# A change to a kernel

A Trainium2 kernel in raw Bass. Each change is traced through the code before it is run; then its result is given, and at the end why.

## The inputs

From the reference program:

~~~python
D_MODEL = 1024
BATCH = 1
SEQ = 1024
DEPTH = 1
DEC_BATCH = 8
DEC_SEQ = 8
PAST_LEN = 512
PAGE_SIZE = 128
DA_HEADS = 4
DA_HD = 64
DA_VD = 2 * DA_HD
DA_WIDTH = DA_HEADS * DA_VD
DA_QK = DA_HEADS * 2 * DA_HD
RW_HEADS = 8
RW_HD = 64
RW_WIDTH = RW_HEADS * RW_HD
RW_W_RANK = 64
RW_A_RANK = 64
RW_G_RANK = 128
RW_PROJ = 3 * RW_WIDTH + RW_W_RANK + RW_A_RANK + RW_G_RANK
RW_GN_EPS = 64e-5
MIX_WIDTH = DA_WIDTH + RW_WIDTH
IN_PROJ = 2 * DA_QK + DA_WIDTH + RW_PROJ
PEER_HEADS = 8
PEER_NKEYS = 128
PEER_EXPERTS = PEER_NKEYS * PEER_NKEYS
PEER_KD = 128
PEER_TOPK = 16
PEER_CHUNK = 128
ROPE_THETA = 10000.0
Q_BLOCK = 128
NORM_EPS = 1e-6
NEG_INF = -1e30
kernel_name = 'hybrid_diffattn_rwkv7_peer_step'
~~~

The reference program's inputs, by name, type and shape:

~~~text
x_prompt: float32 [1, 1024, 1024]
x_sample: float32 [8, 8, 1024]
cache_k: float32 [1, 40, 128, 4, 128]
cache_v: float32 [1, 40, 128, 4, 128]
state_wkv: float32 [1, 8, 8, 64, 64]
state_shift: float32 [1, 8, 1792]
page_table: int32 [8, 4]
attn_norm: float32 [1, 1024]
w_in: float32 [1, 1024, 3328]
w_out: float32 [1, 1024, 1024]
da_lambda_q1: float32 [1, 64]
da_lambda_k1: float32 [1, 64]
da_lambda_q2: float32 [1, 64]
da_lambda_k2: float32 [1, 64]
da_subln: float32 [1, 128]
rw_mu: float32 [1, 1792]
rw_w0: float32 [1, 512]
rw_w_up: float32 [1, 64, 512]
rw_a0: float32 [1, 512]
rw_a_up: float32 [1, 64, 512]
rw_g_up: float32 [1, 128, 512]
rw_k_k: float32 [1, 512]
rw_k_a: float32 [1, 512]
rw_r_k: float32 [1, 8, 64]
rw_ln_w: float32 [1, 512]
rw_ln_b: float32 [1, 512]
ffn_norm: float32 [1, 1024]
peer_wq: float32 [1, 1024, 2048]
peer_sub_keys: float32 [1, 8, 2, 128, 128]
peer_u: float32 [1, 16384, 1024]
peer_v: float32 [1, 16384, 1024]
final_norm: float32 [1024]
~~~

## The kernel

This version passes the check below. Parts that the changes do not touch are left out, as marked.

~~~python
from contextlib import ExitStack
import numpy as np
import concourse.bass as bass
from concourse import mybir
F32 = mybir.dt.float32
U32 = mybir.dt.uint32
I32 = mybir.dt.int32
ALU = mybir.AluOpType
ACT = mybir.ActivationFunctionType
AX_X = mybir.AxisListType.X
P = 128
D = 1024
# ... lines 13 to 23 left out
HD = 64
# ... lines 25 to 36 left out
PH = 8
NK = 128
TOPK = 16
# ... lines 40 to 78 left out
LAST = NT - 1
# ... lines 80 to 82 left out
NJ = P // 8
QUART = D // 4
PER = NJ * PH
# ... lines 86 to 112 left out
ACT_LAG, SUM_LAG = 2, 3
# ... lines 114 to 135 left out
def pulls():
    plan = []
    for t, items in enumerate(DURING):
        costs = costs_of(items)
        total, spent, i = sum(costs), 0.0, 0
        length = PER if t < len(DURING) - 1 else PER + LAST_OP_BY
# ... lines 142 to 148 left out
    return plan + [0] * (LAST * PER - len(plan))
# ... lines 150 to 156 left out
def peer(nc, T):
# ... lines 158 to 170 left out
    def begin(t):
        return min(t * PER, TOTAL)
# ... lines 173 to 176 left out
    def run(slot, stage):
# ... lines 178 to 188 left out
        for n in range(TOTAL):
            t, k = n // PER, n % PER
# ... lines 191 to 221 left out
    with ExitStack() as ctx:
# ... lines 223 to 249 left out
        part = m.sb("part", [P, 2, 2, TOPK], U32)
# ... lines 251 to 282 left out
        with ExitStack() as early:
# ... lines 284 to 289 left out
            ip_turn = e.sb("turn", [P, 2, 512])
# ... lines 291 to 419 left out
        psO = m.ps("psO", [P, 4, QUART])
# ... lines 421 to 431 left out
        f = sems("fg", """hn_in y_in gy_in pick_ready hnR_done hnR_ready gl_ready dotted gelu_done Z_ready v_used out_taken
# ... lines 433 to 465 left out
        def _(sp):
# ... lines 467 to 477 left out
            def project(tiles):
# ... lines 479 to 494 left out
                for u in range(NG * len(tiles) + 1):
# ... lines 496 to 503 left out
                    if u:
# ... lines 505 to 511 left out
                        else:
                            sp.wait_ge(ip["copied"], copied_of(g_ + 1))
                            at_ = slice((n - NV) * IG, (n - NV) * IG + cn)
# ... lines 515 to 655 left out
                        sp.wait_ge(op["summed"], 2 * t + 2)
                        load_wk(0)
                        load_wk(1)
                    if k == 15:
                        sp.wait_ge(op["added"], t + 1)
                        sp.dma_start(T["h"][rows(t, R), :], op_h[0:R]).then_inc(op["h_stored"], 16)
                    if k == 17:
                        sp.wait_ge(op["hn_ready"], t + 1)
                        sp.dma_start(hn_rows[rows(t, R), :], op_hn[0:R]).then_inc(op["hn_stored"], 16)
                    if k in (21, 24):
                        sp.wait_ge(op["scores_done"], NC * t + (k - 18) // 3)
                        load_wk((k - 21) // 3 + 2)
                    if k == 25 and t < LAST:
                        sp.wait_ge(op["hn_turned"], 2 * t + 2)
                        sp.wait_ge(op["h_stored"], 16 * (t + 1))
                        sp.wait_ge(op["hn_stored"], 16 * (t + 1))
                        load_p(t + 1)
                    yield
            def topk(t):
                for _ in range(TOPK_STEPS):
                    yield
            def load_hn(t):
                R = rows_of(t)
                sp.wait_ge(op["hn_stored"], 16 * (t + 1))
                if t:
                    sp.wait_ge(f["hnR_done"], 2 * NJ * t)
                sp.dma_start(hn[0:R, :], hn_rows[rows(t, R), :]).then_inc(f["hn_in"], 16)
            def load_gy(t):
                sp.wait_ge(c["gate_turned"], t + 1)
                for x in range(4):
                    sp.dma_start(gy[32 * x:32 * x + 32, :],
                                 T["final_norm"][x * QUART:(x + 1) * QUART].partition_broadcast(32)).then_inc(f["gy_in"], 16)
            def load_y(t):
                n = 4 if t < LAST else 2
                sp.wait_ge(op["h_stored"], 16 * (t + 1))
                for x, src in enumerate(quarters(T["h"], t)):
                    sp.dma_start(y[32 * x:32 * x + 32, 0:n, :], src).then_inc(f["y_in"], 16)
            def store_y(t):
                n = 4 if t < LAST else 2
                sp.wait_ge(f["y_ready"], t + 1)
                for x, dst in enumerate(quarters(T["y_all"], t)):
                    sp.dma_start(dst, y[32 * x:32 * x + 32, 0:n, :]).then_inc(f["y_stored"], 16)
            def slot(n):
                t, k = n // PER, n % PER
                if n == 0:
                    project_stored(passes[-1])
                    for i in range(2):
                        sp.wait_ge(wk_stored[i], 16 * PH)
                    load_hn(0)
# ... lines 705 to 711 stand in the diff
                    load_y(t)
                if t < LAST and k == 118:
                    load_hn(t + 1)
            run(slot, {"ip": project, "wk": fold_keys, "tm": mix_in_time, "at": attend, "op": project_out, "topk": topk})
            store_y(LAST)
            sp.wait_ge(f["y_stored"], 64 * NT)
            sp.wait_ge(s["state_stored"], 32)
        @block.gpsimd
        def _(pool):
            nc.gpsimd.memset(eps[:, 0:1], EPS).then_inc(set_up, 1)
            nc.gpsimd.memset(eps[:, 1:2], GN_EPS).then_inc(set_up, 1)
            nc.gpsimd.memset(Z[:], 0.0).then_inc(set_up, 1)
            nc.gpsimd.memset(Sp[:], 0.0).then_inc(set_up, 1)
            nc.gpsimd.memset(state[:], 0.0).then_inc(set_up, 1)
            nc.gpsimd.memset(wa_0[:], 0.0).then_inc(set_up, 1)
            nc.gpsimd.memset(ones[:], 1.0).then_inc(set_up, 1)
            def project(tiles):
                for _ in range(steps_of(("ip", tiles))):
                    yield
            def fold_keys(_):
                for _ in range(WK_STEPS):
                    yield
            def mix_in_time(t):
                for _ in TM_LABELS:
                    yield
            def project_out(t):
                for _ in range(OP_STEPS):
                    yield
            def attend(t):
                if t < LAST:
                    for _ in range(AT_STEPS):
                        yield
                    return
                def pages_of(dst, src, sem, b):
                    for n in range(NPAGE):
                        pool.indirect_dma_start(dst[b % 2][:, n, :], None, T[src], bass.IndirectOffsetOnAxis(
                            ap=pidx[:, b * NPAGE + n:b * NPAGE + n + 1], axis=0)).then_inc(sem[b % 2], 16)
                for k in range(SB_LEAD):
                    if k == SB_LEAD - 1:
                        pool.wait_ge(at["pidx_ready"], 1)
                        pool.wait_ge(s["state_stored"], 32)
                        for b in range(2):
                            pages_of(kp, "cache_k", kp_in, b)
                            pages_of(vp, "cache_v", vp_in, b)
                    yield
                for k in range(SB_STEPS * (SB - 1) + SB_LONG):
                    for b in range(SB):
                        if k - SB_STEPS * b == 9 and b + 2 < SB:
                            pool.wait_ge(at["kp_turned"], 2 * b + 2)
# ... lines 761 to 770 left out
            def slot(n):
# ... lines 772 to 778 left out
                if n == begin(t):
                    pool.wait_ge(c["idx_ready"], t + 1)
                if n >= NBUF:
                    pool.wait_ge(f["v_used"], n - NBUF + 1)
# ... lines 783 to 786 left out
        def _(pe):
# ... lines 788 to 854 left out
            def from_state(n, pr, cp, bank, smp):
# ... lines 856 to 859 left out
                for i in range(2):
                    hp = slice(64 * i, 64 * i + 64)
# ... lines 862 to 865 left out
            def mix_in_time(t):
                if t == 0:
                    pe.wait_ge(tm_const_in, 16 * TM_CONSTS_IN)
                for t in (t,):
                    R, smp = rows_of(t), int(t == LAST)
                    G = 1 if smp else 2
                    NL = SLEVELS if smp else LEVELS
                    for k in TM_LABELS:
# ... lines 874 to 878 left out
                        if k == 10:
                            pe.wait_ge(s["act_part"], NA * t + LO_COPIED)
                            for n in range(2):
                                half = slice(64 * n, 64 * n + 64)
# ... lines 883 to 906 left out
                        if k in (22, 23):
                            n = k - 22
                            pe.wait_ge(s["copied"], 4 * t + 4)
                            for h in range(RH):
                                hp = slice(64 * (h % 2), 64 * (h % 2) + 64)
                                for cc in range(G):
                                    tok = slice(cc * CH, (cc + 1) * CH)
# ... lines 914 to 917 left out
                        if k == 25:
                            pe.wait_ge(s["ml_ready"], LEVELS * t + 1)
                            pe.wait_ge(s["masked"], 2 * t + 2)
                            square(0, R, G, eye, s["x_done"])
                        lv = (k - 27) // 4 + 1
                        if 27 <= k < 47 and lv < NL:
                            if (k - 27) % 4 == 0:
                                pe.wait_ge(s["t_ready"], LEVELS * t + lv)
                                pe.wait_ge(s["ml_ready"], LEVELS * t + lv + 1)
                                square(lv, R, G, Tn, s["x_done"])
                            if (k - 27) % 4 == 2:
                                pe.wait_ge(s["x_copied"], (LEVELS - 1) * t + lv)
                                for h in range(RH):
                                    for cc in range(G):
                                        cp, bank, col = slice(cc * CH, (cc + 1) * CH), h // 4, h % 4 * CH
# ... lines 933 to 939 left out
                        if 48 <= k < 48 + 6 * G:
                            u = 2 * t + cc
                            cp = slice(cc * CH, (cc + 1) * CH)
# ... lines 943 to 959 left out
                            if kc == 4:
# ... lines 961 to 963 left out
                                for h in range(RH):
                                    if h % 2 == 0:
                                        from_state(1, h // 2, cp, 1, smp)
                                    hc = slice(h * CH, (h + 1) * CH)
# ... lines 968 to 972 left out
                                if not smp:
                                    for h in range(RH):
                                        hp = slice(64 * (h % 2), 64 * (h % 2) + 64)
                                        hc = slice(h * CH, (h + 1) * CH)
# ... lines 977 to 980 left out
                        if smp and k in (55, 57, 59, 61):
                            part, n = (k - 55) // 4, (k - 55) // 2 % 2
                            cp = slice(0, CH)
                            pe.wait_ge(s["big_ready"], (k - 55) // 2 + 1)
                            pe.wait_ge(s["y_centered"], t + 1)
                            for h in range(4 * part, 4 * part + 4):
                                hp = slice(64 * (h % 2), 64 * (h % 2) + 64)
# ... lines 988 to 992 left out
            def square(lv, R, G, right, done):
                for h in range(RH):
                    for cc in range(G):
                        cp = slice(cc * CH, (cc + 1) * CH)
# ... lines 997 to 1000 left out
            def attend(t):
# ... lines 1002 to 1004 left out
                for t in (t,):
                    n = (t + 1) * P
                    for k in range(AT_STEPS):
# ... lines 1008 to 1016 left out
                        if 7 <= k < 39:
                            if kh == 0:
                                pe.wait_ge(at["copied"], 2 * t + 2)
                                pe.wait_ge(at["o_copied"], u)
                                for cc in range(2):
                                    part = slice(cc * HD, (cc + 1) * HD)
                                    for k0 in range(0, n, 512):
                                        kn = min(512, n - k0)
                                        last = nc.tensor.matmul(B[:, 2 * cc + k0 // 512, 0:kn], qT[part, h, :],
                                                                kT[part, h, k0:k0 + kn], start=True, stop=True)
# ... lines 1027 to 1126 left out
                        if n0 == 6:
                            last.then_inc(op["summed"], 1)
                    if k == 17:
                        pe.wait_ge(op["hn_ready"], t + 1)
                        for n in range(KD):
                            last = nc.tensor.transpose(B[:, n // 4, n % 4 * P:n % 4 * P + R], op_hn[0:R, n * P:(n + 1) * P],
                                                       ident[0:R, 0:R])
                            if n % 4 == 3:
                                last.then_inc(op["hn_turned"], 1)
                    if 19 <= k < 19 + 3 * NC and (k - 19) % 3 < 2:
                        n_, q_ = (k - 19) // 3, (k - 19) % 3
                        if q_ == 0:
                            pe.wait_ge(op["hnT"], 2 * t + 2)
                            pe.wait_ge(wk_in[n_ % 2], 16 * (2 * t + n_ // 2 + 1))
                        for n in range(4 * q_, 4 * q_ + 4):
                            last = nc.tensor.matmul(B[0:R, n_, :], mix[:].rearrange("p (k t) -> p k t", k=KD)[:, n, 0:R],
                                                    wkr[:, n_ % 2, :, n, :], start=(n == 0), stop=(n == KD - 1))
                        if q_ == 1:
                            last.then_inc(op["scores_done"], 1)
                    yield
            def topk(t):
                for k in range(TOPK_STEPS):
                    if k == TOPK_STEPS - 3:
                        pe.wait_ge(c["idxE_ready"], t + 1)
                        pe.wait_ge(f["y_root"], max(t - 1, 0))
                        for h in range(PH):
                            last = nc.tensor.matmul(psW[:, h * NJ:(h + 1) * NJ], spread[:, h].rearrange("p i k -> p (i k)"),
                                                    by8[:], start=True, stop=True)
                        last.then_inc(c["idx_turned"], 1)
                    if k == TOPK_STEPS - 2:
                        pe.wait_ge(c["idx_ready"], t + 1)
                        pe.wait_ge(c["gateE_ready"], t + 1)
                        for h in range(PH):
                            last = nc.tensor.matmul(psW[:, PER + h * NJ:PER + (h + 1) * NJ],
                                                    spread[:, h].rearrange("p i k -> p (i k)"), by8[:], start=True, stop=True)
                        last.then_inc(c["gate_turned"], 1)
                    yield
            def repeat_hn(g_, half):
                t, j, _ = slots[g_ * PH]
                if half == 0:
                    pe.wait_ge(f["hn_in"], 16 * (t + 1))
                    pe.wait_ge(f["pick_ready"], g_ + 1)
                pe.wait_ge(f["hnR_ready"], 2 * g_ + half)
                nc.tensor.matmul(psH[:], pick[:].rearrange("p i k -> p (i k)"),
                                 hn[:, half * 512:(half + 1) * 512], start=True, stop=True).then_inc(f["hnR_done"], 1)
            def sum_y(t):
                pe.wait_ge(f["y_squared"], 4 * (t + 1))
                pe.wait_ge(c["gate_ready"], min(t + 2, NT))
                nc.tensor.matmul(psW[:, 0:4], mod32[:].rearrange("p x r -> p (x r)"), st[:, 4:8],
# ... lines 1176 to 1185 stand in the diff
                                            start=(turn == 0 and h == 0), stop=False, skip_group_check=True)
                last.then_inc(f["v_used"], 1)
            def slot(n):
                t, j, h = slots[n]
                if n == 0:
                    repeat_hn(0, 0)
                    repeat_hn(0, 1)
                if h in (2, 5) and n - h + PH < TOTAL:
# ... lines 1194 to 1200 stand in the diff
                v_sum(n)
            sum_y(LAST)
        @block.scalar
        def _(act):
            act.wait_ge(set_up, 7)
            def project(tiles):
                base = units_before(tiles)
                for i, t in enumerate(tiles):
                    yield
                    act.wait_ge(ip_x_in[t % 2], 16 * (t // 2 + 1))
                    if i == 0 and base:
                        act.wait_ge(ip["rotated"], rotated_of(base))
                    nc.scalar.activation(ip_turn[:].rearrange("p a b -> p (a b)"), ip_xs[t % 2], ACT.Square, accum_out=ip_r[:, 0, t:t + 1]
                                         ).then_inc(ip["summed"], 1)
                    act.wait_ge(ip["summed"], t + 1)
                    nc.scalar.activation(ip_r[:, 1, t:t + 1], ip_r[:, 0, t:t + 1], ACT.Sqrt, bias=eps[:, 0:1],
                                         scale=1.0 / D).then_inc(ip["squared"], 1)
                    yield
                    yield
                for u in range(NG * len(tiles) + 1):
                    if u:
                        g_ = base + u - 1
                        t, n = ip_units[g_]
                        if n >= NQ:
                            act.wait_ge(ip["done"], g_ + 1)
                            act.wait_ge(ip_stored[g_ % 2], stored_of(g_, g_ % 2))
                            act.wait_ge(ip["scaled"], t + 1)
                            nc.scalar.activation(ip_o[:, g_ % 2, 0, 0:cols_of(n)], ipB[:, g_ % 3, 0:cols_of(n)], ACT.Copy,
                                                 scale=ip_r[:, 2, t:t + 1]).then_inc(ip["copied"], 1)
                    if base == 0 and u == NG:
                        act.wait_ge(at["lam_dots"], 1)
                        nc.scalar.activation(lam[:, 0:2], lam[:, 2:4], ACT.Exp).then_inc(at["lam_exp"], 1)
                    yield
                    yield
            def fold_keys(_):
                for k in range(WK_STEPS):
                    u = k - 1
                    if 0 <= u < len(wk_units) and wk_units[u][2] == 0:
                        what, c_, _ = wk_units[u]
                        act.wait_ge(wk["done"], u + 1)
                        if what == "T":
                            nc.scalar.activation(wqT[:, c_ % 2, 0:512], ipB[:, u % 3, :], ACT.Copy).then_inc(wk_out[0], 1)
                        else:
                            act.wait_ge(wk_stored[c_ % 2], 16 * (c_ // 2))
                            nc.scalar.activation(wkc[:, c_ % 2, 0:4, :], ipB[:, u % 3, :].rearrange("p (k n) -> p k n", k=4),
                                                 ACT.Copy).then_inc(wk_out[0], 1)
                    yield
            def mix_in_time(t):
                for t in (t,):
                    R, smp = rows_of(t), int(t == LAST)
                    G = 1 if smp else 2
                    NL = SLEVELS if smp else LEVELS
                    for k in TM_LABELS:
# ... lines 1254 to 1301 left out
                        if 48 <= k < 48 + 6 * G:
                            u = 2 * t + cc
                            cp = slice(cc * CH, (cc + 1) * CH)
# ... lines 1305 to 1381 left out
                        square(LAST, SROWS)
                    if k == 2:
                        root(LAST, SROWS)
                    yield
            def project_out(t):
                R = rows_of(t)
                for k in range(OP_STEPS):
                    if k == 5:
                        for half in range(2):
                            act.wait_ge(op["turned"], 2 * t + half + 1)
                            nc.scalar.activation(op_mT[:, 4 * half:4 * half + 4, 0:R],
                                                 B[:, half, :].rearrange("p (k t) -> p k t", k=4)[:, :, 0:R],
                                                 ACT.Copy).then_inc(op["copied"], 1)
                    if k == 15:
                        act.wait_ge(op["added"], t + 1)
                        nc.scalar.activation(op_hn[0:R], op_h[0:R], ACT.Square, accum_out=st[0:R, 16:17]
                                             ).then_inc(op["squared"], 1)
                        act.wait_ge(op["squared"], t + 1)
                        nc.scalar.activation(st[0:R, 17:18], st[0:R, 16:17], ACT.Sqrt, bias=eps[0:R, 0:1],
                                             scale=1.0 / D).then_inc(op["root"], 1)
                    if k == 18:
                        for half in range(2):
                            act.wait_ge(op["hn_turned"], 2 * t + half + 1)
                            nc.scalar.activation(mix[:].rearrange("p (k t) -> p k t", k=KD)[:, 4 * half:4 * half + 4, 0:R],
                                                 B[:, half, :].rearrange("p (k t) -> p k t", k=4)[:, :, 0:R],
                                                 ACT.Copy).then_inc(op["hnT"], 1)
                    if k >= 21 and k % 3 == 0 and (k - 21) // 3 < NC:
                        n_ = (k - 21) // 3
                        act.wait_ge(op["scores_done"], NC * t + n_ + 1)
                        if t:
                            act.wait_ge(c["sc_read"], PH * (t - 1) + 2 * n_ + 2)
                        nc.scalar.activation(scores[0:R, 2 * n_:2 * n_ + 2, :].rearrange("p h n -> p (h n)"), B[0:R, n_, :],
                                             ACT.Copy).then_inc(op["sc_copied"], 1)
                    yield
            def topk(t):
                for k in range(TOPK_STEPS):
                    if k == TOPK_STEPS - 5:
                        act.wait_ge(c["below_ready"], t + 1)
                        nc.scalar.activation(best[:], best[:], ACT.Exp).then_inc(c["exp_done"], 1)
                    yield
            def make_pick(g_):
                j = slots[g_ * PH][1]
                act.wait_ge(f["hnR_done"], 2 * g_)
                nc.scalar.activation(pick[:], ident[:, 8 * j:8 * j + 8].unsqueeze(2).broadcast_to([P, 8, TOPK]),
                                     ACT.Copy).then_inc(f["pick_ready"], 1)
            def repeat_hn(g_, half):
                act.wait_ge(f["hnR_done"], 2 * g_ + half + 1)
                if g_ >= 2 and half == 0:
                    act.wait_ge(f["dotted"], (g_ - 1) * PH)
# ... lines 1431 to 1437 stand in the diff
                                         ).then_inc(f["y_squared"], 1)
            def root_y(t):
                act.wait_ge(f["y_summed"], t + 1)
                nc.scalar.activation(st[:, 8:12], psW[:, 0:4], ACT.Sqrt, bias=eps[:, 0:1],
                                     scale=1.0 / D).then_inc(f["y_root"], 1)
            def gate(n):
                col, h = n % NBUF, slots[n][2]
                act.wait_ge(f["dotted"], n + 1)
                nc.scalar.activation(gelu[:, col:col + 1], dot[:, col:col + 1], ACT.Gelu_apprx_tanh).then_inc(f["gelu_done"], 1)
                if h == 0:
                    act.wait_ge(f["gl_ready"], n // PH + 1)
                act.wait_ge(f["gelu_done"], n + 1)
                if n >= NZ:
                    act.wait_ge(f["v_used"], n - NZ + 1)
                nc.scalar.activation(Z[:, n % NZ, 24:32], gl[:, n // PH % 2, h, :], ACT.Copy,
                                     scale=gelu[:, col:col + 1]).then_inc(f["Z_ready"], 1)
            def slot(n):
                t, j, h = slots[n]
                if n == 0:
                    act.wait_ge(const_in, 16 * CONSTS_IN)
                    make_pick(0)
                    repeat_hn(0, 0)
                    repeat_hn(0, 1)
                if n - h + PH < TOTAL:
                    if h == 0:
                        make_pick(n // PH + 1)
                    if h in (4, 7):
# ... lines 1465 to 1473 stand in the diff
            for n in range(TOTAL - ACT_LAG, TOTAL):
                gate(n)
            norm_y(LAST)
            root_y(LAST)
        @block.vector
        def _(dve):
            dve.wait_ge(set_up, 7)
            dve.wait_ge(first_in, 16 * FIRST_IN)
            chain = Chain(dve, dve_chain)
            def constants():
                dve.wait_ge(const_in, 16 * CONSTS_IN)
                nc.vector.reduce_sum(mod8[:], ident[:].rearrange("p (j i) -> p i j", i=8), axis=AX_X)
                nc.vector.reduce_sum(by8[:], ident[:].rearrange("p (j i) -> p j i", i=8), axis=AX_X)
                for x in range(4):
                    nc.vector.reduce_sum(mod32[:, x, :], ident[:].rearrange("p (x r) -> p r x", r=32), axis=AX_X)
                chain(nc.vector.reduce_sum(lane[:], ident[:].rearrange("p (i k) -> p i k", i=8), axis=AX_X))
                for i in range(2):
                    nc.vector.tensor_tensor_reduce(lam_pr[:, i, :], lam_in[:, 2 * i, :], lam_in[:, 2 * i + 1, :], 1.0,
                                                   0.0, ALU.mult, ALU.add, lam[:, 2 + i:3 + i])
                nc.vector.memset(hst[:], 0.0).then_inc(at["lam_dots"], 1)
                dve.wait_ge(at["lam_exp"], 1)
                chain(nc.vector.tensor_tensor(lam[:, 2:3], lam[:, 1:2], lam[:, 0:1], ALU.subtract))
                chain(nc.vector.tensor_scalar(lam[:, 3:4], lam[:, 2:3], LAM0, None, ALU.subtract))
            def project(tiles):
                base = units_before(tiles)
                for i, t in enumerate(tiles):
                    yield
                    yield
                    for half in range(2):
                        dve.wait_ge(ip["turned"], 2 * t + half + 1)
                        if i == 0 and base:
                            dve.wait_ge(ip["done"], base)
                        if i == 0 and base >= wk_base:
                            for n in range(2):
                                dve.wait_ge(wk_stored[n], 16 * PH)
                        nc.vector.tensor_tensor(ip_xT[:, i, 4 * half:4 * half + 4, :],
                                                ipB[:, half, :].rearrange("p (k t) -> p k t", k=4),
                                                ip_g[:, 4 * half:4 * half + 4].unsqueeze(2).broadcast_to([P, 4, P]),
                                                ALU.mult).then_inc(ip["xT"], 1)
                    dve.wait_ge(ip["squared"], t + 1)
                    dve.wait_ge(ip["rope_in"], 16 * (t + 1))
                    chain(nc.vector.reciprocal(ip_r[:, 2, t:t + 1], ip_r[:, 1, t:t + 1]))
                    nc.vector.tensor_scalar(ip_rope[:, i].rearrange("p a d -> p (a d)"), ip_rope[:, i].rearrange("p a d -> p (a d)"),
                                            ip_r[:, 2, t:t + 1], None, ALU.mult).then_inc(ip["scaled"], 1)
                    yield
                for u in range(NG * len(tiles) + 1):
                    if u:
                        g_ = base + u - 1
                        t, n = ip_units[g_]
                        if n < NQ:
# ... lines 1524 to 1537 left out
                            nc.vector.tensor_tensor(ip_o[:, g_ % 2, 0, :], ip_turn[:, 0, :], ip_turn[:, 1, :], ALU.add
# ... lines 1539 to 1571 left out
            def mix_in_time(t):
                if t == 0:
                    dve.wait_ge(tm_const_in, 16 * TM_CONSTS_IN)
                for t in (t,):
                    R, smp = rows_of(t), int(t == LAST)
                    G = 1 if smp else 2
# ... lines 1578 to 1584 left out
                    for k in TM_LABELS:
                        if k == 3:
# ... lines 1587 to 1591 left out
                            nc.vector.tensor_tensor(ps[0:R], ps[0:R], p[0:R], ALU.add).then_inc(s["dve_part"], 1)
# ... lines 1593 to 1605 left out
                        if k == 14:
# ... lines 1607 to 1609 left out
                            chain(nc.vector.scalar_tensor_tensor(k2[0:R], k2[0:R], 1.0, ps[0:R, W:2 * W], ALU.add, ALU.mult))
# ... lines 1611 to 1658 left out
                        if not smp:
                            if k == 47:
                                scale_state(t, 0)
                            if k in (53, 59):
# ... lines 1663 to 1665 left out
                                for i in range(2):
                                    half = slice(64 * i, 64 * i + 64)
                                    last = nc.vector.tensor_tensor(state[half], Sp[half, :, i, :], B[half, 0, 0:NPAIR * RD].rearrange(
                                        "p (n i) -> p n i", n=NPAIR), ALU.add)
# ... lines 1670 to 1675 left out
                        else:
# ... lines 1677 to 1705 left out
                            if k == 62:
                                dve.wait_ge(s["st_done"], 2 * t + 4)
                                for pr in range(NPAIR):
                                    last = nc.vector.tensor_tensor(sstate[:, pr], sstate[:, pr], B[:, pr, :].rearrange(
                                        "p (b i) -> p b i", b=SB), ALU.add)
# ... lines 1711 to 1715 left out
                        if k == (53 if smp else 60):
                            dve.wait_ge(s["yy_done"], 2 * t + G)
                            yp = heads(B[0:R, 1, :])
                            if smp:
                                yp = heads(yc[0:R])
                                chain(nc.vector.tensor_copy(yc[0:R], B[0:R, 1, :]))
                                chain(nc.vector.tensor_tensor(yp[:, 1::2, :], yp[:, 1::2, :], B[0:R, 0, 256:512].rearrange(
                                    "p (h d) -> p h d", h=NPAIR), ALU.add))
# ... lines 1724 to 1727 left out
                        if k == 61:
                            dve.wait_ge(op["scores_done"], NC * t)
                            chain(nc.vector.tensor_tensor(heads(mix[0:R, RW:2 * RW]), heads(v), over(hs[0:R, 6, :], R), ALU.mult))
                            chain(nc.vector.tensor_tensor(mix[0:R, RW:2 * RW], mix[0:R, RW:2 * RW], vec["ln_b"][0:R], ALU.add))
# ... lines 1732 to 1734 left out
                        if k == 64:
# ... lines 1736 to 1739 left out
                            chain(nc.vector.tensor_tensor(mix[0:R, RW:2 * RW], mix[0:R, RW:2 * RW], yc[0:R], ALU.add))
                            nc.vector.tensor_tensor(mix[0:R, RW:2 * RW], mix[0:R, RW:2 * RW], g[0:R], ALU.mult).then_inc(s["out_ready"], 1)
                        yield
            def scale_state(t, cc):
                for i in range(2):
                    half = slice(64 * i, 64 * i + 64)
# ... lines 1746 to 1749 left out
            def attend(t):
# ... lines 1751 to 1753 left out
                for t in (t,):
                    n = (t + 1) * P
                    for k in range(AT_STEPS):
# ... lines 1757 to 1766 left out
                        if 7 <= k < 39:
                            if kh == 1:
                                for cc in range(2):
                                    dve.wait_ge(at["scored"], 2 * u + cc + 1)
                                    sc_ = B[:, 2 * cc:2 * cc + 2, :].rearrange("p b k -> p (b k)")
                                    chain(nc.vector.tensor_tensor(sc_[:, n - P:n], sc_[:, n - P:n], causal[:], ALU.add))
# ... lines 1773 to 1775 left out
                            if kh == 3:
# ... lines 1777 to 1780 left out
                                nc.vector.scalar_tensor_tensor(prob[:, 0, 0:n], prob[:, 0, 0:n], inv[:, 0:1], prob[:, 1, 0:n],
                                                               ALU.mult, ALU.add).then_inc(at["A_ready"], 1)
# ... lines 1783 to 1799 left out
            def attend_sample():
                for k in range(SB_LEAD):
                    if k == 4:
# ... lines 1803 to 1805 left out
                        nc.vector.tensor_scalar(pidx[:], pagef[:], float(PAGE), prow[:, 0:1], ALU.mult,
                                                ALU.add).then_inc(at["pidx_ready"], 1)
                        chain(nc.vector.scalar_tensor_tensor(coefl[:], coef[:, 1:2], lam[:, 3:4], coef[:, 0:1], ALU.mult,
                                                                ALU.add))
# ... lines 1810 to 1815 left out
                for k in range(SB_STEPS * (SB - 1) + SB_LONG):
                    if k == 0:
                        dve.wait_ge(at["turned"], 2 * NT)
                        for cc in range(2):
                            for h in range(H):
                                part_ = slice(cc * HD, (cc + 1) * HD)
# ... lines 1822 to 1825 left out
                    for b in range(SB):
                        kb = k - SB_STEPS * b
                        if kb == 5:
                            dve.wait_ge(at["scored"], 2 * PT * H + b + 1)
                            chain(nc.vector.tensor_tensor(B[:, 3, 0:ST], B[:, 3, 0:ST], new_mask[:], ALU.add))
# ... lines 1831 to 1834 left out
                        if kb == 7:
                            dve.wait_ge(at["exp_done"], 2 * PT * H + b + 1)
                            chain(nc.vector.tensor_tensor(inv[:, 0:1], sums[:, 0:1], sums[:, 1:2], ALU.add))
# ... lines 1838 to 1851 left out
            def project_out(t):
                R = rows_of(t)
                for k in range(OP_STEPS):
                    if k == 14:
                        dve.wait_ge(op["summed"], 2 * t + 2)
                        dve.wait_ge(op["h_in"], 16 * (t + 1))
                        nc.vector.tensor_tensor(op_h[0:R], op_h[0:R], B[0:R, 2:4, :].rearrange("p b n -> p (b n)"),
                                                ALU.add).then_inc(op["added"], 1)
# ... lines 1860 to 1866 left out
            def topk(t):
# ... lines 1868 to 1882 left out
                def pairs(h):
                    chain(nc.vector.tensor_copy(topf[:], topi[:]))
                    chain(nc.vector.tensor_tensor(cand[:], top[:, 0].unsqueeze(3).broadcast_to([P, 2, TOPK, TOPK]),
                                                  top[:, 1].unsqueeze(2).broadcast_to([P, 2, TOPK, TOPK]), ALU.add))
# ... lines 1887 to 1893 left out
                def places(h):
                    nc.vector.tensor_scalar(part[:, 0], besti[:], 4, None, ALU.logical_shift_right)
                    chain(nc.vector.tensor_scalar(part[:, 1], besti[:], 15, None, ALU.bitwise_and))
                    chain(nc.vector.tensor_copy(partf[:], part[:]))
# ... lines 1898 to 1902 left out
                    chain(last)
                def numbers(h):
                    for cc in range(2):
                        last = nc.vector.tensor_tensor(hit[:, 2 * cc:2 * cc + 2], hit[:, 2 * cc:2 * cc + 2],
                                                       topf[:, cc].unsqueeze(2).broadcast_to([P, 2, TOPK, TOPK]), ALU.mult)
                    chain(last)
                    chain(nc.vector.reduce_sum(row[:].rearrange("p c i k -> p (c i k)"),
                                               hit[:].rearrange("p c k a -> p (c k) a"), axis=AX_X))
                    nc.vector.scalar_tensor_tensor(ef[:, h:h + 2, :], row[:, 0], float(NK), row[:, 1], ALU.mult,
                                                   ALU.add).then_inc(c["best_read"], 1)
                    dve.wait_ge(c["best_read"], PH // 2 * t + h // 2 + 1)
                for h in range(0, PH, 2):
                    for i in range(2):
                        for cc in range(2):
                            top_of(h + i, i, cc)
                            yield
                    if h == 0:
                        dve.wait_ge(c["gate_turned"], t)
                        dve.wait_ge(f["y_ready"], max(t - 1, 0))
                    pairs(h)
                    select(h, 0)
                    yield
                    select(h + 1, 1)
                    yield
                    places(h)
                    yield
                    numbers(h)
                    yield
                chain(nc.vector.tensor_copy(most[:], best[:, :, 0:1]))
                nc.vector.tensor_tensor(best[:], best[:], most[:].broadcast_to([P, PH, TOPK]),
                                        ALU.subtract).then_inc(c["below_ready"], 1)
                yield
                yield
                nc.vector.tensor_tensor(spread[:], ef[:].unsqueeze(2).broadcast_to([P, PH, 8, TOPK]),
                                        mod8[:].unsqueeze(1).unsqueeze(3).broadcast_to([P, PH, 8, TOPK]),
                                        ALU.mult).then_inc(c["idxE_ready"], 1)
                dve.wait_ge(c["exp_done"], t + 1)
                chain(nc.vector.reduce_sum(sm[:, 0, :], best[:], axis=AX_X))
                chain(nc.vector.reciprocal(sm[:, 1, :], sm[:, 0, :]))
                chain(nc.vector.tensor_tensor(best[:], best[:], sm[:, 1, :].unsqueeze(2).broadcast_to([P, PH, TOPK]), ALU.mult))
                yield
                yield
                dve.wait_ge(c["idx_turned"], t + 1)
                nc.vector.tensor_copy(idx[:, t % 2, :], psW[:, 0:PER]).then_inc(c["idx_ready"], 1)
                nc.vector.tensor_tensor(spread[:], best[:].unsqueeze(2).broadcast_to([P, PH, 8, TOPK]),
                                        mod8[:].unsqueeze(1).unsqueeze(3).broadcast_to([P, PH, 8, TOPK]),
                                        ALU.mult).then_inc(c["gateE_ready"], 1)
                yield
                dve.wait_ge(c["gate_turned"], t + 1)
# ... lines 1952 to 1962 stand in the diff
                dve.wait_ge(f["gy_in"], 64 * min(t + 1, LAST))
                chain(nc.vector.reciprocal(st[:, 12:16], st[:, 8:12]))
                for i in range(n):
                    last = nc.vector.scalar_tensor_tensor(y[:, i, :], y[:, i, :], st[:, 12 + i:13 + i], gy[:], ALU.mult,
                                                          ALU.mult)
                last.then_inc(f["y_ready"], 1)
            def spread_gate(g_):
                t, j, _ = slots[g_ * PH]
                if g_ >= 2:
                    dve.wait_ge(f["Z_ready"], (g_ - 1) * PH)
                dve.wait_ge(c["gate_ready"], t + 1)
                nc.vector.tensor_tensor(gl[:, g_ % 2], gateT[:, t % 2, :, j:j + 1].broadcast_to([P, PH, 8]),
                                        lane[:].unsqueeze(1).broadcast_to([P, PH, 8]), ALU.mult).then_inc(f["gl_ready"], 1)
            def slot(n):
                t, j, h = slots[n]
                b = n % NBUF
                if n == 0:
# ... lines 1980 to 1996 stand in the diff
    x[:SEQ] = np.asarray(inputs["x_prompt"]).reshape(SEQ, D)
    x[SEQ:SEQ + SROWS] = np.asarray(inputs["x_sample"]).reshape(SROWS, D)
    a = {"x": x}
    for name in ("cache_k", "cache_v"):
        c = np.asarray(inputs[name])
        a[name] = np.ascontiguousarray(c.reshape(-1, H * VD))
    for name in ("attn_norm", "w_in", "w_out", "da_lambda_q1", "da_lambda_k1", "da_lambda_q2", "da_lambda_k2",
                 "da_subln", "rw_mu", "rw_w0", "rw_w_up", "rw_a0", "rw_a_up", "rw_g_up", "rw_k_k", "rw_k_a",
                 "rw_ln_w", "rw_ln_b", "ffn_norm", "peer_wq"):
        a[name] = np.ascontiguousarray(np.asarray(inputs[name])[0])
    for name in ("attn_norm",):
        a[name] = np.ascontiguousarray(a[name].reshape(KD, P).T)
    a["final_norm"] = np.ascontiguousarray(inputs["final_norm"])
    a["rw_r_k"] = np.ascontiguousarray(np.asarray(inputs["rw_r_k"]).reshape(RW))
    a["sub_keys"] = np.ascontiguousarray(np.asarray(inputs["peer_sub_keys"])[0].transpose(3, 0, 1, 2))
    a["experts"] = np.concatenate([np.asarray(inputs["peer_u"])[0], np.asarray(inputs["peer_v"])[0]], axis=1)
    a["page_table"] = np.ascontiguousarray(np.asarray(inputs["page_table"]).reshape(1, SB * NPAGE).astype(np.int32))
    s = np.asarray(inputs["state_wkv"])[0]
    a["state"] = np.ascontiguousarray(s.reshape(SB, RH // 2, 2, RD, RD).transpose(2, 4, 1, 0, 3).reshape(P, RH // 2, SB, RD))
    diag = np.zeros((P, RH // 2, SB, 2, RD), np.float32)
    for i in range(2):
        diag[i * RD:(i + 1) * RD, :, :, i] = a["state"][i * RD:(i + 1) * RD]
    a["state_diag"] = diag
    a["shift"] = np.ascontiguousarray(np.asarray(inputs["state_shift"])[0])
    a["ident"] = np.eye(P, dtype=np.float32)
    a["iota16"] = np.arange(TOPK, dtype=np.float32)
    at = np.arange(P)
    a["causal"] = np.where(at[None, :] <= at[:, None], 0.0, NEG).astype(np.float32)
    step, use = at % ST, at % 32 < 16
    a["new_mask"] = np.where(np.arange(ST)[None, :] <= step[:, None], 0.0, NEG).astype(np.float32)
    a["coef"] = np.stack([at % 32 < 8, use & (at % 32 >= 8)], axis=1).astype(np.float32)
    a["pick"] = (use[:, None] & ((at // 32 * ST + step)[:, None] == np.arange(4 * ST)[None, :])).astype(np.float32)
    a["prow"] = at[:, None].astype(np.float32)
    s_, t_ = at[:, None], at[None, :]
    same = s_ // CH == t_ // CH
    a["eye"] = np.concatenate([np.eye(CH)] * 2).astype(np.float32)
    a["cum_p"] = (same * ((s_ <= t_).astype(np.float32) - (s_ % CH < CH // 2))).astype(np.float32)
    a["cum_s"] = ((s_ // ST == t_ // ST) & (s_ <= t_)).astype(np.float32)
    quarter = at // (CH // 2)
    a["tot_p"] = (quarter[:, None] == np.arange(4)[None, :]).astype(np.float32)
    a["tot_s"] = (at[:, None] // ST == np.arange(SB)[None, :]).astype(np.float32)
    sc, tc = at[:, None] % CH, np.arange(CH)[None, :]
    a["tri_p"] = np.stack([sc < tc, sc <= tc], axis=1).astype(np.float32)
    one = sc // ST == tc // ST
    a["tri_s"] = np.stack([one & (sc < tc), one & (sc <= tc)], axis=1).astype(np.float32)
    a["levels"] = np.stack([(sc >> (n + 1) == tc >> (n + 1)) & (sc >> n & 1 == 0) & (tc >> n & 1 == 1)
                            for n in range(6)], axis=1).astype(np.float32)
    a["seq_of"] = np.broadcast_to((np.arange(CH)[None, :] // ST == np.arange(SB)[:, None])[None], (P, SB, CH)).astype(np.float32)
# ... lines 2045 to 2086 left out
~~~

## The check

Each version is built for the chip and then run in the instruction-level simulator with its race detector on. The run must end, and the outputs must be finite and agree with the reference within bounds. A version can fail by a data race, a semaphore race, a deadlock, NaN or inf, wrong values, a read of memory that it has not written, or a refusal by the build. The simulator fills memory that was never written with NaN and refuses most reads of bytes that still belong to an earlier tile.

## Change 1, to the kernel above

~~~diff
--- before.py
+++ after.py
@@ -705,7 +705,7 @@
                     load_y(0)
                 if t and k == 4:
                     load_gy(t)
-                if t and k == 20:
+                if t and k == 22:
                     store_y(t - 1)
                 if t and k == 32:
                     sp.wait_ge(f["y_stored"], 64 * t)
@@ -1176,10 +1176,10 @@
                                  start=True, stop=True).then_inc(f["y_summed"], 1)
             def v_sum(n):
                 t, j, h = slots[n]
-                if n == begin(t):
-                    pe.wait_ge(f["out_taken"], t)
+                turn = j % 4
+                if t and turn == 0 and h == 0:
+                    pe.wait_ge(f["out_taken"], 4 * (t - 1) + j // 4 + 1)
                 pe.wait_ge(f["Z_ready"], n + 1)
-                turn = j % 4
                 for x in range(4):
                     last = nc.tensor.matmul(psO[32 * x:32 * x + 32, j // 4, :], Z[:, n % NZ, 24 - 8 * turn:56 - 8 * turn],
                                             buf[n % NBUF][:, D + x * QUART:D + (x + 1) * QUART],
@@ -1194,7 +1194,7 @@
                     repeat_hn(n // PH + 1, (h - 2) // 3)
                 if n >= SUM_LAG:
                     v_sum(n - SUM_LAG)
-                if t and n == begin(t) + 8:
+                if t and n == begin(t) + 11:
                     sum_y(t - 1)
             run(slot, {"ip": project, "wk": fold_keys, "tm": mix_in_time, "at": attend, "op": project_out, "topk": topk})
             for n in range(TOTAL - SUM_LAG, TOTAL):
@@ -1431,7 +1431,7 @@
                 nc.scalar.activation(hnR[:, g_ % 2, half * 512:(half + 1) * 512], psH[:], ACT.Copy).then_inc(f["hnR_ready"], 1)
             def norm_y(t):
                 G = 4 if t < LAST else 2
-                act.wait_ge(f["out_taken"], t + 1)
+                act.wait_ge(f["out_taken"], 4 * t + G)
                 for n in range(4):
                     act.wait_ge(f["y_squared"], 4 * t + n)
                     nc.scalar.activation(junk, y[:, min(n, G - 1), :], ACT.Square, accum_out=st[:, 4 + n:5 + n]
@@ -1465,9 +1465,9 @@
                         repeat_hn(n // PH + 1, (h - 4) // 3)
                 if n >= ACT_LAG:
                     gate(n - ACT_LAG)
-                if t and n == begin(t) + 5:
+                if t and n == begin(t) + 8:
                     norm_y(t - 1)
-                if t and n == begin(t) + 11:
+                if t and n == begin(t) + 13:
                     root_y(t - 1)
             junk = psW[:, 256:512]
             run(slot, {"ip": project, "wk": fold_keys, "tm": mix_in_time, "at": attend, "op": project_out, "topk": topk})
@@ -1952,11 +1952,11 @@
                 nc.vector.tensor_copy(gateT[:, t % 2].rearrange("p h j -> p (h j)"), psW[:, PER:2 * PER]
                                       ).then_inc(c["gate_ready"], 1)
                 yield
-            def take_out(t):
-                n = 4 if t < LAST else 2
-                dve.wait_ge(f["y_in"], 64 * (t + 1))
-                dve.wait_ge(f["v_used"], begin(t + 1))
-                nc.vector.tensor_tensor(y[:, 0:n, :], y[:, 0:n, :], psO[:, 0:n, :], ALU.add).then_inc(f["out_taken"], 1)
+            def take_out(t, i):
+                if i == 0:
+                    dve.wait_ge(f["y_in"], 64 * (t + 1))
+                dve.wait_ge(f["v_used"], begin(t) + PER // 4 * (i + 1))
+                nc.vector.tensor_tensor(y[:, i, :], y[:, i, :], psO[:, i, :], ALU.add).then_inc(f["out_taken"], 1)
             def norm_y(t):
                 n = 4 if t < LAST else 2
                 dve.wait_ge(f["y_root"], t + 1)
@@ -1980,17 +1980,20 @@
                     spread_gate(0)
                 if h == 0:
                     dve.wait_ge(f["hnR_ready"], 2 * (n // PH + 1))
-                if t and n == begin(t) + SUM_LAG - 1:
-                    take_out(t - 1)
+                if t and n == begin(t) + 6:
+                    take_out(t - 1, 3)
+                for i in range(3 if t < LAST else 1):
+                    if n == begin(t) + PER // 4 * (i + 1) + 14:
+                        take_out(t, i)
                 dve.wait_ge(gathered[b], 16 * (n // NBUF + 1))
                 nc.vector.tensor_tensor_reduce(buf[b][:, 0:D], buf[b][:, 0:D], hnR[:, n // PH % 2, :], 1.0, 0.0, ALU.mult,
                                                ALU.add, dot[:, n % (NBUF):n % (NBUF) + 1]).then_inc(f["dotted"], 1)
                 if h == 6 and n - h + PH < TOTAL:
                     spread_gate(n // PH + 1)
-                if t and n == begin(t) + 14:
+                if t and n == begin(t) + 16:
                     norm_y(t - 1)
             run(slot, {"ip": project, "wk": fold_keys, "tm": mix_in_time, "at": attend, "op": project_out, "topk": topk})
-            take_out(LAST)
+            take_out(LAST, 1)
             norm_y(LAST)
 def host_arrays(inputs):
     x = np.zeros((ROWS, D), np.float32)
~~~

### Trace

1. The diff, hunk by hunk.
   - SP: `store_y(t - 1)` moves from k 20 to k 22.
   - PE `v_sum`: the single wait on `out_taken` at `begin(t)` becomes one per quarter, `4 * (t - 1) + j // 4 + 1`. It guards `psO[:, j // 4, :]`.
   - PE: `sum_y(t - 1)` moves from 8 to 11 (`psW[:, 0:4]`).
   - ACT `norm_y`: waits `out_taken` >= `4 * t + G`.
   - ACT: `norm_y` moves from 5 to 8 and `root_y` from 11 to 13.
   - DVE `take_out(t, i)`: adds one quarter, `psO[:, i, :]`, into `y[:, i, :]`, after `v_used` reaches the end of that quarter.
   - DVE slots: quarter 3 of t-1 at slot 6; quarters 0 to 2 of t at 46, 78 and 110; `norm_y` moves from 14 to 16; the tail calls `take_out(LAST, 1)`.

2. Constants. NJ = 128 // 8 = 16, PER = 16 * 8 = 128, QUART = 256. There are 1024 + 64 rows, so nine tiles and LAST = 8. The last tile has n = 2 quarters, hence 64 slots and TOTAL = 1088. The last quarter-1 wait is `begin(8) + 32 * 2` = 1024 + 64 = 1088, which equals the total of `v_used`, so it can be met.

3. Does the count of `out_taken` agree on both sides? Tile 0 gives increments 1, 2, 3 (slots 46, 78, 110) and 4 (slot 134). PE in tile 1 waits 1 at j = 0, 2 at j = 4, 3 at j = 8 and 4 at j = 12. In tile 8, PE waits 29 and 30 at j = 0 and 4; those are quarters 0 and 1 of tile 7. For tile 8, `range(1)` gives increment 33 at slot 1024 + 46 = 1070, and the tail gives 34. ACT waits 4 * 8 + 2 = 34. All increments come from DVE in one order, so the counts agree.

4. Can the moved calls block each other? At DVE slot `begin(t) + 6`, `take_out(t - 1, 3)` needs `v_used` = 128t, which PE reaches in slot `begin(t) + 2` from `Z_ready` that ACT raises by slot `begin(t) + 1`. ACT's `norm_y` at 8 follows DVE slot 6. `sum_y` at 11 needs `y_squared` from ACT slot 8. `root_y` at 13 needs `y_summed` from PE slot 11. DVE `norm_y` at 16 needs `y_root` from ACT slot 13, and SP's store at 22 needs `y_ready`. On this path each wait points at an earlier slot. The lines of `run` that place `topk` among the slots are left out, so its exact slots cannot be checked against the shift of three.

5. Is `y` filled before the earlier `take_out(t, 0)`? DVE waits `y_in` >= 64 * (t + 1). SP calls `load_y(t)` at k 32 after `y_stored` >= 64 * t, and the store at 22 precedes it. Slot 46 is later than 32. Quarters 1 to 3 follow in DVE order after quarter 0's wait. The old y of tile t-1 has been read by ACT (its `y_squared` feeds `sum_y`) and scaled by DVE before `y_ready`, so the reload does not overwrite live data.

6. Does a quarter's sum survive until it is read? `start=(turn == 0 and h == 0)` fires at j = 0, 4, 8, 12. A start at j = 4 clears written-bits across the bank, but quarter 0 is finished by then and the data remain. Only one group per bank and quadrant is open at a time. `Z` spans 24 - 8 * turn to 56 - 8 * turn, width 32, for turn 0 to 3, as before. The values stand on this account.

7. Where do the quarters lie? `psO = m.ps("psO", [P, 4, QUART])` with 4-byte entries (the width of matmul output) is 4 * 256 * 4 = 4096 bytes per partition. A bank is 2 KiB, so quarters 0 and 1 share one bank, and 2 and 3 share the next, given that the tensor starts on a bank. The `m.ps` body is left out; any other start would still leave neighbouring quarters sharing a bank somewhere.

8. What may PE do during `take_out(t, 0)`? The read is gated by `v_used` >= 128t + 32. The next PE writes are `v_sum(128t + 32)` onward, into `psO[32 * x:..., 1, :]`, same bank, all four quadrants. In those slots PE waits `out_taken` >= 4 * (t - 1) + 2 (nothing for t = 0), which DVE gave in the previous tile, and `Z_ready` >= n + 1. Neither refers to quarter 0 of the present tile.
   At DVE slot 46, `take_out` comes before that slot's dot product, so `dotted` stands at 128t + 46. ACT may therefore have raised `Z_ready` to 128t + 46, and PE may run `v_sum` for slots 32 to 45 of the tile while DVE reads columns 0 to 255 of the bank. DVE waits only for 32 of them.

9. Does anything else on the path close that overlap? `buf` reuse goes through `v_used`, which PE raises itself. `repeat_hn` waits `hnR_ready`, raised by ACT. In tile 0 no PE wait names an event after this `take_out` until work that needs dot 46. Up to 14 `v_sum` calls are thus unordered with the read.
   The removed pair was different: the old DVE wait covered all of tile t, and PE's first `v_sum` of the next tile waited for `out_taken`, so every psO read was fenced at both ends. That fence is gone.

10. Do the other quarters repeat it? At slot 78, quarter 1 (first bank) is read while PE writes quarter 2 (second bank), so the banks differ. At slot 110, quarter 2 is read while PE writes quarter 3, both in the second bank: the same overlap. At slot 6 of the next tile, quarter 3 (second bank) is read while PE writes quarter 0 of the new tile (first bank), which is clear. In tile 8, quarter 0 at slot 1070 meets quarter 1 again. The bytes are disjoint in every case, so only bank sharing is at issue.

11. The Trainium skill's page on PSUM states that a TensorE write and a VectorE read in one bank and one 32-partition quadrant collide even at disjoint columns, and that the hardware does not arbitrate, so guards belong to the bank. The read covers all 128 partitions and `v_sum` writes all four quadrants, so no quadrant separates them.

12. Weighing. Semaphore counts, the y lifetime and the accumulation values close. The unordered PE write and DVE read in one psO bank, first at slot 46 of tile 0, remains open. It depends on schedule for actual simultaneity, but nothing orders the two, and PE normally runs three slots behind, next to the read. The forecast is a PSUM bank conflict; the main doubt is whether disjoint columns are flagged.

Verdict before the run: it fails with a data race (chance of passing: 36 in 100).

### Result

The version failed with a data race.

~~~text
PsumBankConflict: PSUM bank conflict (core 0): DVE READ(pe_psO) and the earlier PE WRITE(pe_psO) both use PSUM bank 0, partitions 0-31, and nothing orders them: the earlier instruction is PE instruction #2370 and engine DVE is only synchronized with PE instructions through #2323.
Prior Instruction I-8492 :  PE Matmult wait:S[pe_fg_Z_ready]>=45 out=[dt.float32@pe_psO_set+256:[[1024, 32], [1, 256]]] in=[dt.float32@pe_buf4_set+1024:[[2048, 128], [1, 256]], dt.float32@pe_Z_set+16:[[224, 128], [1, 32]]] start_tensor_calc=False stop_tensor_calc=False tile_size=(128, 32) tile_position=(0, 0) 
Current Instruction I-28622 : DVE TensorTensor wait:S[pe_fg_v_used]>=32 out=[dt.float32@pe_y_set:[[1024, 128], [1, 256]]] in=[dt.float32@pe_y_set:[[1024, 128], [1, 256]], dt.float32@pe_psO_set:[[1024, 128], [1, 256]]] op=AluOpType.add  update:S[pe_fg_out_taken]++1
~~~

## Trying a fix

Step 8 found this fault. The DVE wait `v_used` >= 32 is `take_out(0, 0)`; the PE write waiting for `Z_ready` >= 45 is `v_sum(44)`, quarter 1 at column 256 of bank 0. Alternating banks, with PE waits two quarters back, keeps the quarter-wise takes.

~~~diff
--- before.py
+++ after.py
@@ -1178,9 +1178,9 @@
                 t, j, h = slots[n]
                 turn = j % 4
-                if t and turn == 0 and h == 0:
-                    pe.wait_ge(f["out_taken"], 4 * (t - 1) + j // 4 + 1)
+                if 4 * t + j // 4 > 1 and turn == 0 and h == 0:
+                    pe.wait_ge(f["out_taken"], 4 * t + j // 4 - 1)
                 pe.wait_ge(f["Z_ready"], n + 1)
                 for x in range(4):
-                    last = nc.tensor.matmul(psO[32 * x:32 * x + 32, j // 4, :], Z[:, n % NZ, 24 - 8 * turn:56 - 8 * turn],
+                    last = nc.tensor.matmul(psO[32 * x:32 * x + 32, j // 4 % 2 * 2 + j // 8, :], Z[:, n % NZ, 24 - 8 * turn:56 - 8 * turn],
                                             buf[n % NBUF][:, D + x * QUART:D + (x + 1) * QUART],
                                             start=(turn == 0 and h == 0), stop=False, skip_group_check=True)
@@ -1957,5 +1957,5 @@
                     dve.wait_ge(f["y_in"], 64 * (t + 1))
                 dve.wait_ge(f["v_used"], begin(t) + PER // 4 * (i + 1))
-                nc.vector.tensor_tensor(y[:, i, :], y[:, i, :], psO[:, i, :], ALU.add).then_inc(f["out_taken"], 1)
+                nc.vector.tensor_tensor(y[:, i, :], y[:, i, :], psO[:, i % 2 * 2 + i // 2, :], ALU.add).then_inc(f["out_taken"], 1)
             def norm_y(t):
                 n = 4 if t < LAST else 2
~~~

Quarters 0 and 2 use bank 0, quarters 1 and 3 bank 1. Before reusing a bank, PE waits for its previous quarter: 4t+1 at j = 8 comes from DVE slot 46, before PE slot 67; 4t+2 comes from slot 78, before 99. Tile 8 waits 31 and 32, already reachable. Starts clear only finished sums. The left-out placement of `topk` against the moved norm calls is the remaining risk, and a smaller one. Chance of passing: 87 in 100.

The patched version passed the check.

The run confirms the remapping and its waits in the check; the patched version was not run on a chip. The patch cures the fault: a read in one bank meets only later quarters in the other, until `out_taken` covers it. It keeps all the quarter-wise takes but gives up slack: at j = 8 and j = 12 PE now waits for quarters 0 and 1 of the same tile. No run tested the patch's three changes (the PE wait, the write index and the read index) singly.

## Why change 1 failed

The rule is bank-wise ordering, from the Trainium skill's PSUM page: a guard has to cover the bank in each 32-partition quadrant that both engines touch, not only the columns. Change 1 let DVE read quarter 0 after waiting for that quarter's sums alone, while PE could still write quarter 1 in the same bank and quadrants. In the kernel before the change, DVE waited for `begin(t + 1)` and PE waited for `out_taken` before its next tile. A chip is exposed too: the page says that a TensorE write and VectorE read overlapping in one bank and quadrant raise an error and mostly return wrong data.

The trace in hindsight. Steps 7 to 11 decided it: shared bank, `v_used` covering one quarter, guard by bank. Step 8, "DVE waits only for 32 of them" and "`v_sum` for slots 32 to 45", is false: at slot 40 DVE also waited `hnR_ready` >= 12, behind a PE matmul issued in slot 37 after v_sum(33), so 32 and 33 are ordered. Step 9's "Up to 14" is at most 12 (34 to 45); the depth of `buf` is left out and may lower it. The message settles step 7's alignment guess and step 12's doubt about disjoint columns. Step 10's overlap of quarters 2 and 3 was not reached by the failing run; in the patched version these quarters lie in different banks. Step 4's left-out `topk` placement is settled for the patched version, which keeps the moved slots.

To carry over. When one PSUM drain is split into smaller reads, compute the bank and the 32-partition quadrants of each piece and check that no access by another engine to the same bank and quadrant is left unordered with it; disjoint columns do not help.
